# A change to a kernel

A Trainium2 kernel in Tile. Each change is traced through the code before it is run; then its result is given, and at the end why.

## The inputs

From the reference program:

~~~python
D_MODEL = 1024
BATCH = 1
SEQ = 128
DEPTH = 1
DEC_BATCH = 1
DEC_SEQ = 1024
PAST_LEN = 128
GRID_W = 64
HEAD_SIZE = 64
D_RWKV = D_MODEL // 2
N_HEADS_RWKV = D_RWKV // HEAD_SIZE
D_CONV = D_MODEL // 2
CONV_WIDTH = 3
LORA_DECAY = 64
LORA_ICLR = 64
D_FF = 2816
N_DIR = 2
N_MOD = 9
N_NORMS = 6
EPS_RMS = 1e-6
EPS_GN = 64e-5
HALF_STEP = 0.5
D_IN = 4 * D_RWKV + 3 * D_CONV + 2 * D_MODEL
kernel_name = "bidir_rwkv7_shortconv_macaron_prefix_dit_step"
_first_inputs = setup_inputs
_narrow_inputs = setup_inputs
~~~

The reference program's inputs, by name, type and shape:

~~~text
x_prompt: float32 [1, 128, 1024]
x_sample: float32 [1, 1024, 1024]
c: float32 [1, 1024]
state_rwkv: float32 [1, 1, 2, 8, 64, 64]
c_ctx: float32 [1024]
w_mod: float32 [1, 1024, 9216]
b_mod: float32 [1, 9216]
norm_g: float32 [1, 6, 1024]
ffn1_w13: float32 [1, 1024, 5632]
ffn1_w2: float32 [1, 2816, 1024]
ffn2_w13: float32 [1, 1024, 5632]
ffn2_w2: float32 [1, 2816, 1024]
w_in: float32 [1, 1024, 5632]
mu_shift: float32 [1, 2, 2, 1024]
decay_w0: float32 [1, 2, 512]
decay_w1: float32 [1, 2, 1024, 64]
decay_w2: float32 [1, 2, 64, 512]
iclr_a0: float32 [1, 2, 512]
iclr_a1: float32 [1, 2, 1024, 64]
iclr_a2: float32 [1, 2, 64, 512]
k_k: float32 [1, 512]
k_a: float32 [1, 512]
r_k: float32 [1, 8, 64]
gn_gain: float32 [1, 512]
gn_bias: float32 [1, 512]
conv_w: float32 [1, 3, 512]
conv_b: float32 [1, 512]
w_branch_a: float32 [1, 512, 1024]
w_branch_b: float32 [1, 512, 1024]
w_out: float32 [1, 1024, 1024]
~~~

## The kernel

This version passes the check below. Parts that the changes do not touch are left out, as marked.

~~~python
from contextlib import ExitStack
import numpy as np
import concourse.bass as bass
import concourse.tile as tile
from concourse import mybir
from concourse._compat import with_exitstack
F32 = mybir.dt.float32
F32R = mybir.dt.float32r
I32 = mybir.dt.int32
AF = mybir.ActivationFunctionType
ALU = mybir.AluOpType
AX = mybir.AxisListType
PSUM = bass.MemoryType.PSUM
DRAM = bass.MemoryType.DRAM
D = 1024
NCTX = 128
NLAT = 1024
T = NCTX + NLAT
FF = 2816
CDEC = float(np.exp(-0.5))
NT = 3
TW = T // NT
LEAD = 3000
SEGS = [[(0, 128, 0), (128, 384, 1)], [(0, 384, 1)], [(0, 384, 1)]]
C_ID, C_BO, C_MF, C_MB, C_SM, C_SEL, C_ONE, C_E, C_N = 0, 128, 256, 384, 512, 772, 774, 776, 856
# ... lines 26 to 49 left out
def body(ctx: ExitStack, tc: tile.TileContext, I: dict, y_prompt, y_sample, new_state):
    nc = tc.nc
    V, G, S, PE, SP = nc.vector, nc.gpsimd, nc.scalar, nc.tensor, nc.sync
    def pool(stack, name, bufs=1, space=None):
        kw = {} if space is None else {"space": space}
        return stack.enter_context(tc.tile_pool(name=name, bufs=bufs, **kw))
    per = pool(ctx, "per")
# ... lines 57 to 66 left out
        return psp.tile([128, TW], F32, name=name, tag=tag, bufs=1 if tag in ("yy", "oc") else 2)
# ... lines 68 to 71 left out
    ident = cst[:, C_ID:C_ID + 128]
    bones = cst[:, C_BO:C_BO + 128]
    masks = [cst[:, C_MF:C_MF + 128], cst[:, C_MB:C_MB + 128]]
# ... lines 75 to 92 left out
    rkvd = [[dram.tile([128, T], F32, name=f"rkvd{i}_{p}") for p in range(4)] for i in range(3)]
    thd_ = [[[dram.tile([128, T], F32, name=f"thd{d}{i}{p}") for p in range(4)] for i in range(2)] for d in range(2)]
    kkd = [dram.tile([128, T], F32, name=f"kkd{p}") for p in range(4)]
# ... lines 96 to 106 left out
        S.activation(out=hi, in_=src, func=AF.Copy)
        V.tensor_tensor(out=lo, in0=src, in1=hi.bitcast(F32), op=ALU.subtract)
    def load_w(src, nk):
        out = []
        with tc.high_priority(offset=LEAD):
            for k0 in range(0, nk, 4):
                n = min(4, nk - k0)
                st = wp["st"].tile([128, 4, 128], F32, name="wst", tag="wst")
# ... lines 115 to 132 left out
        V.tensor_scalar(out=h, in0=x, scalar1=-0.5, scalar2=None, op0=ALU.mult)
        V.tensor_scalar(out=y.bitcast(I32), in0=x.bitcast(I32), scalar1=1, scalar2=None, op0=ALU.arith_shift_right)
        V.tensor_scalar(out=y.bitcast(I32), in0=y.bitcast(I32), scalar1=-1, scalar2=0x5F3759DF, op0=ALU.mult, op1=ALU.add)
# ... lines 136 to 142 left out
        V.tensor_scalar(out=x, in0=ps[:, :n], scalar1=scale, scalar2=eps, op0=ALU.mult, op1=ALU.add)
        return newton(x, n)
    def compact(sq, n, rhs, nr, scale, eps, tag="sc"):
        ps = psp.tile([128, 16], F32, name="cps", tag=tag, bufs=1 if tag == "oc" else 2)
# ... lines 147 to 150 left out
        ps = psp.tile([128, TW], F32, name="bcps", tag="sc")
# ... lines 152 to 154 left out
        S.activation(out=bc, in_=ps, func=AF.Copy)
# ... lines 156 to 171 left out
    def sq_acc(ssum, src, first, tag="t", eng=G):
# ... lines 173 to 195 left out
    def mod_direct(mp, hc):
        ps = psp.tile([128, 512], F32, name="mps", tag="sq")
        for k0 in range(0, 8, 2):
            st = mp.tile([128, 2, 512], F32, name="wmod", tag="wmod")
# ... lines 200 to 202 left out
        row = mp.tile([2, 512], F32, name="mrow", tag="mst", bufs=3)
        S.activation(out=row, in_=ps[0:2], func=AF.Copy)
        ps = psp.tile([128, 4, 2], F32, name="mpt", tag="sq")
# ... lines 206 to 209 left out
        V.tensor_tensor(out=mod[:, j0:j0 + n], in0=ps, in1=BM[:, j0:j0 + n].unsqueeze(2).to_broadcast([128, n, 2]), op=ALU.add)
    def mod_half(mp, hc):
        acc = [mp.tile([128, 512], F32, name=f"macc{c}", tag=f"macc{c}", bufs=1) for c in range(2)]
        for k in range(8):
            st = mp.tile([128, 512], F32, name="wmod", tag="mst", bufs=3)
# ... lines 215 to 231 left out
    def mod_pre(name, n, jscale):
        t_ = per.tile([128, 8, 2], F32, name="g_" + name)
        V.scalar_tensor_tensor(out=t_, in0=chunk_(jscale), scalar=1.0, in1=ng(n), op0=ALU.add, op1=ALU.mult)
        return t_
    def mod_post(name, n, jgate, f):
        t_ = per.tile([128, 8, 2], F32, name="p_" + name)
        V.scalar_tensor_tensor(out=t_, in0=chunk_(jgate), scalar=f, in1=ng(n), op0=ALU.mult, op1=ALU.mult)
        return t_
    GROUPS = [3] * 6 + [4]
    def ffn(ap_, op_, sp, w13, w2, lead, between, done, each=None):
# ... lines 242 to 244 left out
        for gi, gn in enumerate(GROUPS):
            first, last = gi == 0, gi == len(GROUPS) - 1
            A = {}
# ... lines 248 to 288 left out
    with ExitStack() as ph:
        op_ = pool(ph, "outp", 1)
        sp = pool(ph, "sp", 1)
        with ExitStack() as p0:
            xr_p = pool(p0, "xr", 2)
            mdp = pool(p0, "md", 4)
            X = [[op_.tile([128, TW], F32, name=f"x{k}_{t}", tag=f"o{k}_{t}") for t in range(NT)] for k in range(8)]
            rows = xr_p.tile([16, 128], F32, name="rows0", tag="crow")
# ... lines 297 to 308 left out
            rows = xr_p.tile([128, 128], F32, name="rows2", tag="xrow2", bufs=1)
            r0 = 0
# ... lines 311 to 345 left out
            prenorm(0, [X[k][0] for k in range(8)], bcs[0], g0, chunk_(0))
            for t in (1, 2):
                rs0 = x_third(t)
                prenorm(t, [X[k][t] for k in range(8)], bcast(rs0, sp), g0, chunk_(0))
            ps = psp.tile([128, 128], F32, name="pr2", tag="sc")
            PE.transpose(ps[:, 0:r0], rows[0:r0], ident[0:r0, 0:r0])
            V.tensor_copy(par[:, 128:128 + r0], ps[:, 0:r0])
            for k in range(8):
                for t in range(NT):
                    SP.dma_start(xd[k][t], X[k][t])
# ... lines 356 to 371 left out
    with ExitStack() as ph:
# ... lines 373 to 377 left out
        def rows_of(name, tag, src, k, eng):
            ps = psp.tile([128, 3, 128], F32, name="pfl", tag="sc")
            for i in range(3):
                PE.transpose(ps[:, i], src[:, i * 128:(i + 1) * 128], ident)
            dst = hp.tile([128, 3, 128], F32, name=name, tag=f"{tag}{k}_0")
            if eng is S:
                S.activation(out=dst, in_=ps, func=AF.Copy)
            else:
                V.tensor_copy(dst, ps)
            return dst
        def between(f):
            if f == 1:
                env["p5"] = mod_post("5", 5, 8, 0.5)
        xt, ot = [], []
        def each(m, o):
            a = tmp("of")
            for lo, hi, c in SEGS[2]:
                S.activation(out=a[:, lo:hi], in_=o[:, lo:hi], func=AF.Copy, scale=env["p5"][:, m, c:c + 1])
            ot.append(rows_of("ot", "hl", a, m, V))
# ... lines 397 to 406 stand in the diff
                    x = tmp("xf")
                    SP.dma_start(x, xd[k][2])
                    xt.append(rows_of("xt", "hh", x, k, S))
            postnorm(t, O, ss, env["p5"], False, False, xpool, sp)
            for i in range(3):
                tt = 3 * t + i
                orow = sp.tile([128, D], F32, name="orow", tag="orow", bufs=2)
                for hf in range(2):
                    ps = psp.tile([128, 4, 128], F32, name="pto", tag="sc")
                    for k in range(4):
                        PE.transpose(ps[:, k], O[hf * 4 + k][t][:, i * 128:(i + 1) * 128], ident)
                    S.activation(out=orow[:, hf * 512:(hf + 1) * 512], in_=ps.rearrange("p a b -> p (a b)"), func=AF.Copy)
                SP.dma_start(y_prompt[0] if tt == 0 else y_sample[0, (tt - 1) * 128:tt * 128], orow)
        ffn(ap_, op_, sp, I["ffn2_w13"][0], I["ffn2_w2"][0], [(0, 1), (2,)], between, done, each)
def mixer(nc, tc, pool, env):
    class E:
        pass
    e = E()
    e.__dict__.update(env)
    V, G, S, PE, SP, I = e.V, e.G, e.S, e.PE, e.SP, e.I
    split, load_w, dense, hx, newton, compact = e.split, e.load_w, e.dense, e.hx, e.newton, e.compact
    ident, bones, masks, smask, sel, ones, per = e.ident, e.bones, e.masks, e.smask, e.sel, e.ones, e.per
    unit = e.unit
    rkvd, thd_, kkd, bvd, gd, gad, gbd, yad, cbvd, xd = e.rkvd, e.thd_, e.kkd, e.bvd, e.gd, e.gad, e.gbd, e.yad, e.cbvd, e.xd
    hh, hl = e.hh, e.hl
    dram = e.dram
    def small(name, n):
        return per.tile([128, n], F32, name=name)
    hw0, ha0 = small("hw0", 8), small("ha0", 8)
    V.tensor_scalar(out=hw0, in0=e.W0, scalar1=0.5, scalar2=None, op0=ALU.mult)
    V.tensor_scalar(out=ha0, in0=e.A0, scalar1=0.5, scalar2=None, op0=ALU.mult)
    c1, c0, c02 = small("c1", 4), small("c0", 4), small("c02", 4)
# ... lines 439 to 444 stand in the diff
    cw2, cb2 = small("cw2", 12), small("cb2", 4)
    V.tensor_scalar(out=cw2, in0=e.CW_, scalar1=0.5, scalar2=None, op0=ALU.mult)
    V.tensor_scalar(out=cb2, in0=e.CB_, scalar1=0.5, scalar2=None, op0=ALU.mult)
    w_in = I["w_in"][0]
    NI = 18
    nd = [dram.tile([2, 16, 1024], F32, name=f"nd{i}") for i in range(NI)]
    xdd = [dram.tile([2, 16, 1024], F32, name=f"xdd{i}") for i in range(NI)]
    with ExitStack() as ph:
        st = pool(ph, "scan_static")
        sc = pool(ph, "scan", 1)
        s2 = pool(ph, "scan2", 2)
        q2 = pool(ph, "q2", 2)
        q1 = pool(ph, "q1", 1)
        ps_, tmp = e.psp, e.tmp
        SG = st.tile([128, 4, 65], F32, name="sg")
# ... lines 460 to 470 stand in the diff
            return lst[(cnt[key] - 1) % len(lst)]
        def proj(col, evac, ts=range(NT)):
            w = load_w(w_in[:, col:col + 128], 8)
            for t in ts:
                ps = ps_.tile([128, TW], F32, name="pj", tag="mm")
                dense(ps, w, 8, hx(t))
                evac(t, ps)
        def to_dram(dst, func=AF.Copy, mk=None, **kw):
            def f(t, ps):
                o = mk() if mk else tmp("fso", tag="s")
                S.activation(out=o, in_=ps, func=func, **kw)
                SP.dma_start(dst[:, t * TW:(t + 1) * TW], o)
            return f
        def job_rkv(p, parts=(range(NT),)):
            for ts in parts:
                for i in range(3):
                    proj(i * 512 + p * 128, to_dram(rkvd[i][p]), ts)
        def job_g(p):
            proj(1536 + p * 128, to_dram(gd[p], AF.Tanh, scale=0.5))
        def job_gate(m):
            proj(3584 + m * 128, to_dram(gad[m], AF.Tanh, scale=0.5))
            proj(3584 + 1024 + m * 128, to_dram(gbd[m], AF.Tanh, scale=0.5))
        def job_conv(j):
            u_ = {}
            def ev_cc(t, ps):
                u_[t] = tmp("ccs")
                S.activation(out=u_[t], in_=ps, func=AF.Copy)
            def ev_xc(t, ps):
# ... lines 499 to 501 left out
                S.activation(out=c, in_=u, func=AF.Identity, scale=cw2[:, 4 + j:5 + j], bias=cb2[:, j:j + 1])
                segs = [(0, 1, 128), (128, 4, 64)] if t == 0 else [(0, 6, 64)]
                for o, n, w_ in segs:
                    uu = u[:, o:o + n * w_].rearrange("p (n w) -> p n w", w=w_)
                    cc = c[:, o:o + n * w_].rearrange("p (n w) -> p n w", w=w_)
                    V.scalar_tensor_tensor(out=cc[:, :, 1:], in0=uu[:, :, :w_ - 1], scalar=cw2[:, j:j + 1], in1=cc[:, :, 1:], op0=ALU.mult, op1=ALU.add)
                    V.scalar_tensor_tensor(out=cc[:, :, :w_ - 1], in0=uu[:, :, 1:], scalar=cw2[:, 8 + j:9 + j], in1=cc[:, :, :w_ - 1], op0=ALU.mult, op1=ALU.add)
                u_[t] = c
            def ev_cb(t, ps):
                o = tmp("fso", tag="s")
                V.tensor_tensor(out=o, in0=u_[t], in1=ps, op=ALU.mult)
                SP.dma_start(cbvd[j][:, t * TW:(t + 1) * TW], o)
# ... lines 514 to 516 left out
        def job_lora(d):
            w = s2.tile([128, 8, 128], F32, name="lw", tag="AB0")
            SP.dma_start(w[:, :, 0:64], I["decay_w1"][0, d].rearrange("(k p) m -> p k m", p=128))
            SP.dma_start(w[:, :, 64:128], I["iclr_a1"][0, d].rearrange("(k p) m -> p k m", p=128))
            wb32 = s2.tile([128, 8, 128], F32, name="lwb", tag="AB0")
# ... lines 522 to 524 left out
            wa32 = s2.tile([128, 8, 128], F32, name="lwa", tag="AB1")
            V.tensor_tensor(out=wa32, in0=w, in1=wb32, op=ALU.subtract)
            def parts(src, p0, t0, p1, t1):
                hi, lo = (p0.tile([128, 8, 128], F32R, name="lph", tag=t0), p1.tile([128, 8, 128], F32R, name="lpl", tag=t1))
                split(hi, lo, src)
                return [(hi[:, k], lo[:, k]) for k in range(8)]
            wa = parts(wa32, s2, "S0", s2, "S0")
            wb = parts(wb32, s2, "S1", s2, "S1")
            w2s = s2.tile([128, 8, 128], F32, name="lw2", tag="AB1")
            G.memset(w2s, 0.0)
            SP.dma_start(w2s[0:64, 0:4], I["decay_w2"][0, d].rearrange("r (k m) -> r k m", m=128))
            SP.dma_start(w2s[64:128, 4:8], I["iclr_a2"][0, d].rearrange("r (k m) -> r k m", m=128))
            w2 = parts(w2s, sc, "un", sc, "lm")
            zs = YL
            for t in range(NT):
                ps = ps_.tile([128, TW], F32, name="lz", tag="sc")
                dense(ps, wb, 8, hx(t))
                S.activation(out=zs[:, t * TW:(t + 1) * TW], in_=ps, func=AF.Copy)
            for t in range(NT):
                ps = ps_.tile([128, TW], F32, name="lz", tag="sc")
                dense(ps, wa, 8, hx(t))
                z = tmp("lzs")
                S.activation(out=z, in_=ps, func=AF.Copy)
                for o0, s0, n in shifted(t, d):
                    V.tensor_tensor(out=z[:, o0:o0 + n], in0=z[:, o0:o0 + n], in1=zs[:, s0:s0 + n], op=ALU.add)
# ... lines 550 to 553 left out
                for i in range(2):
                    for p in range(4):
                        ps2 = ps_.tile([128, TW], F32, name="lo2", tag="sq")
                        dense(ps2, [w2[i * 4 + p]], 1, [(zh, zl)])
                        to_dram(thd_[d][i][p], AF.Tanh, mk=lambda: q2.tile([128, 512], F32, name="lfo", tag="bk")[:, :TW], scale=0.5, bias=(hw0, ha0)[i][:, d * 4 + p:d * 4 + p + 1])(t, ps2)
        def shifted(t, d):
            out = []
            for s0, s1 in ((0, NCTX), (NCTX, T)):
                a, b = max(t * TW, s0), min((t + 1) * TW, s1)
                if a >= b:
                    continue
                if d == 0:
                    a = max(a, s0 + 1)
                else:
                    b = min(b, s1 - 1)
                out.append((a - t * TW, a - 1 if d == 0 else a + 1, b - a))
            return out
        def bload(src, t0, n, tag):
            a = q2.tile([128, 256], F32, name=tag, tag=tag)[:, :n]
            SP.dma_start(a, src[:, t0:t0 + n])
            return a
        def stage_a(p, t0, n, zv, z0):
# ... lines 576 to 587 stand in the diff
            S.activation(out=a, in_=k, func=AF.Square, scale=e.KK_[:, p:p + 1])
            rs = compact(a, nt, sel, 2, 1.0, 1e-12, "oc")
            rb = q1.tile([128, 2, 2, 64], F32, name="rb", tag="o2")
            V.tensor_copy(rb[:, :nt], rs.rearrange("p (i h) -> p i h", h=2).unsqueeze(3).to_broadcast([128, nt, 2, 64]))
            ps = ps_.tile([128, 256], F32, name="kkb", tag="oc", bufs=1)[:, :n]
            for i in range(nt):
                PE.transpose(ps[:, i * 128:(i + 1) * 128], rb[:, i].rearrange("p h k -> p (h k)"), ident)
# ... lines 595 to 604 stand in the diff
            G.tensor_tensor(out=b, in0=b, in1=k, op=ALU.mult)
            V.scalar_tensor_tensor(out=b, in0=r, scalar=rk4[:, p:p + 1], in1=b, op0=ALU.mult, op1=ALU.mult)
# ... lines 607 to 613 stand in the diff
            a = q1.tile([128, 256], F32, name=tag, tag=tag)[:, :n]
            SP.dma_start(a, src[:, t0:t0 + n])
            return a
        def zblock(p, b):
            return ZV[b + 1] if b in (1, 2) else ZV[(p % 2) * 4 + (b == 3)]
        def prepare(p, b):
            stage_a(p, NCTX + b * 256, 256, zblock(p, b), 0)
        def operands(p, d, b, A, it):
            stage_b(p, d, NCTX + b * 256, 256, A, 0, it)
        def stage_b(p, d, t0, n, A, s0, it):
# ... lines 624 to 632 stand in the diff
            L = q1.tile([128, 4, 65], F32, name="fl", tag="fl")[:, :nb]
            fl = "p s t -> p (s t)"
            V.tensor_tensor_scan(out=L.rearrange(fl), data0=smask[:, :nb * 65], data1=sg.rearrange(fl), initial=0.0, op0=ALU.mult, op1=ALU.add)
            Fd = q1.tile([128, 4, 65], F32, name="ff", tag="ff")[:, :nb]
            Gd = q1.tile([128, 4, 65], F32, name="gg", tag="gg")[:, :nb]
            S.activation(out=Fd, in_=L, func=AF.Exp, scale=-CDEC)
            S.activation(out=Gd, in_=L, func=AF.Exp, scale=CDEC)
            if d == 0:
# ... lines 641 to 672 stand in the diff
            ps = t_.ap[0][0]
            return bass.AP(tensor=t_.tensor, offset=t_.offset + r * ps, ap=[[4 * ps, 32], [1, n]])
        def solve(A, it):
            un = sc.tile([128, 1152], F32, name="un", tag="un")
            for r in range(4):
                (SP, S)[r % 2].dma_start(lanes(un, r, 1024), nd[it].rearrange("d u x -> (d u) x"))
            Lm = sc.tile([128, 1024], F32, name="lm", tag="lm")
            V.tensor_copy(Lm[0:64].rearrange("p (i j) -> p j i", j=32), un[0:64, 0:1024].rearrange("p (a b) -> p a b", b=32))
            S.activation(out=Lm[64:128], in_=un[64:128, 0:1024], func=AF.Copy)
            V.memset(ap_(Lm, 0, [(33, 32)]), 1.0)
            X8 = sc.tile([128, 320], F32, name="x8", tag="x8")
            S.activation(out=X8.rearrange("p (b x) -> p b x", b=4), in_=unit.unsqueeze(1).to_broadcast([128, 4, 80]), func=AF.Copy)
            RR = sc.tile([128, 48], F32, name="rr", tag="rr")
            def dot(out, a, b, dims):
                n = int(np.prod(dims))
                pv = ap_(un, 0, [(n // int(np.prod(dims[:k + 1])), dims[k]) for k in range(3)])
                V.tensor_tensor(out=pv, in0=a, in1=b, op=ALU.mult)
                V.tensor_reduce(out=out, in_=pv, axis=AX.X, op=ALU.add)
            for m in range(1, 8):
                dot(ap_(X8, m, [(80, 4), (8, 10)]), ap_(Lm, 32 * m, [(264, 4), (0, 10), (1, m + 1)]), ap_(X8, 0, [(80, 4), (8, 10), (1, m + 1)]), (4, 10, m + 1))
            V.tensor_copy(ap_(YS, 0, [(72, 4), (32, 2), (1, 8)]), ap_(X8, 64, [(80, 4), (8, 2), (1, 8)]))
            for B in range(1, 4):
                n, w = 2 * B, 8 * B
                dot(ap_(RR, 0, [(8, n), (1, 8)]), ap_(Lm, 32 * w, [(0, n), (32, 8), (1, w)]), ap_(YS, 0, [(32, n), (0, 8), (1, w)]), (n, 8, w))
                dot(ap_(YS, w, [(32, n), (1, 8)]), ap_(X8, 80 * B, [(0, n), (1, 8), (8, 8)]), ap_(RR, 0, [(8, n), (0, 8), (1, 8)]), (n, 8, 8))
# ... lines 698 to 784 stand in the diff
            tg = oload(gd[p], t0, n, "ok")
            ps = ps_.tile([128, 256], F32, name="gm", tag="oc", bufs=1)[:, :n]
            PE.matmul(ps, bones, y, start=True, stop=True)
            yc = q1.tile([128, 256], F32, name="yc_", tag="o1")[:, :n]
            V.scalar_tensor_tensor(out=yc, in0=ps, scalar=-1.0 / 64, in1=y, op0=ALU.mult, op1=ALU.add)
            a = q1.tile([128, 256], F32, name="ysq", tag="o2")[:, :n]
            S.activation(out=a, in_=yc, func=AF.Square)
            rs = compact(a, nt, sel, 2, 1.0 / 64, 64e-5, "oc")
            rb = q1.tile([128, 2, 2, 64], F32, name="rb2", tag="o3")
            V.tensor_copy(rb[:, :nt], rs.rearrange("p (i h) -> p i h", h=2).unsqueeze(3).to_broadcast([128, nt, 2, 64]))
            ps = ps_.tile([128, 256], F32, name="gv", tag="oc", bufs=1)[:, :n]
            for i in range(nt):
                PE.transpose(ps[:, i * 128:(i + 1) * 128], rb[:, i].rearrange("p h k -> p (h k)"), ident)
            V.tensor_tensor(out=yc, in0=yc, in1=ps, op=ALU.mult)
            V.scalar_tensor_tensor(out=yc, in0=yc, scalar=gg4[:, p:p + 1], in1=bv, op0=ALU.mult, op1=ALU.add)
            o = q1.tile([128, 256], F32, name="yo", tag="o4")[:, :n]
            V.scalar_tensor_tensor(out=o, in0=tg, scalar=1.0, in1=yc, op0=ALU.add, op1=ALU.mult)
            SP.dma_start(yad[p][:, t0:t0 + n], o)
# ... lines 803 to 836 stand in the diff
                        c = i if d == 0 else 1 - i
# ... lines 838 to 852 stand in the diff
            job_lora(0)
            job_lora(1)
        items = [(p, q) for p in range(4) for q in range(4)] + [(4, 0), (4, 1)]
        fill = {0: [(job_rkv, 1), (job_g, 0)], 1: [(job_rkv, 2), (job_conv, 0)], 2: [(job_rkv, 3), (job_g, 1)],
                3: [(job_g, 2), (job_conv, 1)], 4: [(job_g, 3), (job_conv, 2)], 5: [(job_conv, 3), (job_gate, 0)],
                6: [(job_gate, 1)], 7: [(job_gate, 2)], 8: [(job_gate, 3)], 9: [(job_gate, 4)]}
        late = (5, 6, 7)
        A = {}
        def front(i):
            p, q = items[i]
            A[i] = item_bufs()
            if p < 4:
                operands(p, 0, q, A[i], i)
                operands(p, 1, 3 - q, A[i], i)
            else:
                for pp in range(2):
                    for d in range(2):
                        stage_b(2 * q + pp, d, 0, 128, A[i], 2 * pp, i)
        def ahead(i):
# ... lines 872 to 874 left out
            if p == 4:
                for pp in range(2):
                    stage_a(2 * q + pp, 0, 128, ZV[q], 2 * pp)
            elif q == 0:
                prepare(p, 0)
                prepare(p, 3)
            elif q == 1:
# ... lines 882 to 889 left out
        with chain():
            front(0)
            solve(A[0], 0)
        with beside():
            ahead(1)
        for i, (p, q) in enumerate(items):
            with chain():
                if i + 1 < NI:
                    front(i + 1)
                if p < 4:
                    seq_latent(p, q, A[i], A.get(i + 1) if q < 3 else None)
                else:
                    seq_ctx(q, A[i])
                if i + 1 < NI:
                    solve(A[i + 1], i + 1)
# ... lines 905 to 919 left out
        for nm, src in (("a", yad), ("b", cbvd)):
# ... lines 921 to 985 left out
~~~

## The check

Each version is built for the chip and then run in the instruction-level simulator with its race detector on. The run must end, and the outputs must be finite and agree with the reference within bounds. A version can fail by a data race, a semaphore race, a deadlock, NaN or inf, wrong values, a read of memory that it has not written, or a refusal by the build. The simulator fills memory that was never written with NaN and refuses most reads of bytes that still belong to an earlier tile. Tile gives a tile its slot at its first write; tiles of one tag take their slots in the order in which the code first writes them, while other ready work may be reordered; a deadlock over slots is found when the kernel is built.

## Change 1, to the kernel above

~~~diff
--- before.py
+++ after.py
@@ -397,10 +397,15 @@
         def done(t, O, ss):
             if t == 2:
                 rs = compact(ss, 3, ones, 1, 1.0 / D, 1e-6)
-                for k in range(8):
+                for k in (5, 0, 6, 1, 2, 7, 3, 4):
                     for i in range(3):
-                        V.scalar_tensor_tensor(out=ot[k][:, i], in0=ot[k][:, i], scalar=rs[:, i:i + 1], in1=xt[k][:, i], op0=ALU.mult, op1=ALU.add)
-                    (SP, S)[k % 2].dma_start(y_sample[0, 640:1024, k * 128:(k + 1) * 128].rearrange("(i p) m -> p i m", p=128), ot[k])
+                        if k < 5:
+                            V.scalar_tensor_tensor(out=ot[k][:, i], in0=ot[k][:, i], scalar=rs[:, i:i + 1], in1=xt[k][:, i], op0=ALU.mult, op1=ALU.add)
+                        else:
+                            S.activation(out=ot[k][:, i], in_=ot[k][:, i], func=AF.Copy, scale=rs[:, i:i + 1])
+                    if k >= 5:
+                        G.tensor_tensor(out=ot[k], in0=ot[k], in1=xt[k], op=ALU.add)
+                    SP.dma_start(y_sample[0, 640:1024, k * 128:(k + 1) * 128].rearrange("(i p) m -> p i m", p=128), ot[k])
                 return
             if t == 0:
                 for k in range(8):
@@ -439,6 +444,13 @@
     V.tensor_scalar(out=c1, in0=e.KA_, scalar1=0.5, scalar2=None, op0=ALU.mult)
     V.tensor_scalar(out=c0, in0=e.KA_, scalar1=-0.5, scalar2=1.0, op0=ALU.mult, op1=ALU.add)
     V.tensor_scalar(out=c02, in0=c0, scalar1=2.0, scalar2=None, op0=ALU.mult)
+    fa2, fb2 = ([small(f"{n}{x}", 4) for x in range(2)] for n in ("fa", "fb"))
+    for x in range(2):
+        V.memset(fa2[x], -0.5)
+        V.memset(fb2[x], -0.5)
+        kr = slice(64 - 64 * x, 128 - 64 * x)
+        V.tensor_copy(fa2[x][kr], c1[kr])
+        V.tensor_copy(fb2[x][kr], c0[kr])
     rk4, gg4, gb4 = small("rk4", 4), small("gg4", 4), small("gb4", 4)
     for dst, src in ((rk4, e.RK_), (gg4, e.GG_), (gb4, e.GB_)):
         V.tensor_scalar(out=dst, in0=src, scalar1=0.25, scalar2=None, op0=ALU.mult)
@@ -460,11 +472,11 @@
         YS = st.tile([128, 256], F32, name="ys")
         YL = st.tile([128, T], F32, name="yl")
         ZV = [st.tile([128, 4, 128], F32, name=f"zv{i}") for i in range(6)]
-        RZ = [st.tile([128, 128], F32, name=f"rz{i}") for i in range(2)]
         UB = [st.tile([128, 128], F32, name=f"ub{i}") for i in range(5)]
         G.memset(SG[:, :, 0:1], 0.0)
-        for t_ in ZV + RZ + UB + [YS]:
+        for t_ in UB + [YS]:
             G.memset(t_, 0.0)
+        HR = [slice(0, 64), slice(64, 128)]
         cnt = {"u": 0}
         def rot(lst, key):
             cnt[key] += 1
@@ -576,12 +588,7 @@
             nt, nb = n // 128, n // 64
             r = oload(rkvd[0][p], t0, n, "or")
             k = oload(rkvd[1][p], t0, n, "ok")
-            v = q1.tile([128, 320], F32, name="lv", tag="lv")
-            if t0 == 0:
-                SP.dma_start(v[:, 0:64], rkvd[2][p][:, 0:64])
-                SP.dma_start(v[:, 64:64 + n], rkvd[2][p][:, 0:n])
-            else:
-                SP.dma_start(v[:, 0:64 + n], rkvd[2][p][:, t0 - 64:t0 + n])
+            v = oload(rkvd[2][p], t0, n, "lv")
             ti0 = oload(thd_[0][1][p], t0, n, "od")
             ti1 = oload(thd_[1][1][p], t0, n, "oi")
             a = q1.tile([128, 256], F32, name="sa", tag="o1")[:, :n]
@@ -595,10 +602,13 @@
             kk = q1.tile([128, 256], F32, name="kkn", tag="o3")[:, :n]
             V.scalar_tensor_tensor(out=kk, in0=k, scalar=e.KK_[:, p:p + 1], in1=ps, op0=ALU.mult, op1=ALU.mult)
             SP.dma_start(kkd[p][:, t0:t0 + n], kk)
-            ps = ps_.tile([128, 4, 128], F32, name="vt", tag="oc", bufs=1)
+            ps = ps_.tile([128, 4, 64], F32, name="vt", tag="oc", bufs=1)
             for i in range(nb):
-                PE.transpose(ps[:, i], v[:, i * 64:i * 64 + 128], ident)
-            S.activation(out=zv[64:128, z0:z0 + nb], in_=ps[64:128, 0:nb], func=AF.Copy)
+                for h in range(2):
+                    hr, kr = HR[h], HR[1 - h]
+                    PE.matmul(ps[kr, i], v[hr, i * 64:i * 64 + 64], ident[hr, hr], start=True, stop=True)
+            for h in range(2):
+                S.activation(out=zv[HR[1 - h], z0:z0 + nb, HR[h]], in_=ps[HR[1 - h], 0:nb], func=AF.Copy)
             b = q1.tile([128, 256], F32, name="sb", tag="o4")[:, :n]
             G.tensor_tensor(out=b, in0=ti0, in1=ti1, op=ALU.add)
             V.tensor_scalar(out=b, in0=b, scalar1=c1[:, p:p + 1], scalar2=c02[:, p:p + 1], op0=ALU.mult, op1=ALU.add)
@@ -607,7 +617,7 @@
             ps = ps_.tile([128, 256], F32, name="bon", tag="oc", bufs=1)[:, :n]
             PE.matmul(ps, bones, b, start=True, stop=True)
             o = q1.tile([128, 256], F32, name="bvo", tag="o1")[:, :n]
-            V.tensor_tensor(out=o, in0=v[:, 64:64 + n], in1=ps, op=ALU.mult)
+            V.tensor_tensor(out=o, in0=v, in1=ps, op=ALU.mult)
             S.activation(out=o, in_=o, func=AF.Identity, bias=gb4[:, p:p + 1])
             SP.dma_start(bvd[p][:, t0:t0 + n], o)
         def oload(src, t0, n, tag):
@@ -624,9 +634,12 @@
             nb = n // 64
             td = bload(thd_[d][0][p], t0, n, "ld")
             r = bload(rkvd[0][p], t0, n, "lr")
-            k = bload(rkvd[1][p], t0, n, "lk")
             ti = bload(thd_[d][1][p], t0, n, "li")
-            kk = bload(kkd[p], t0, n, "lkk")
+            kw = q2.tile([128, 2, 256], F32, name="lkw", tag="lkw")[:, :, :n]
+            for h in range(2):
+                hr = slice(64 * h, 64 * h + 64)
+                SP.dma_start(kw[hr, h], kkd[p][hr, t0:t0 + n])
+                SP.dma_start(kw[hr, 1 - h], rkvd[1][p][hr, t0:t0 + n])
             c3 = "p (s t) -> p s t"
             sg = SG[:, :nb]
             V.tensor_scalar(out=sg[:, :, 1:65], in0=td.rearrange(c3, t=64), scalar1=0.5, scalar2=0.5, op0=ALU.mult, op1=ALU.add)
@@ -641,32 +654,36 @@
                 fa, fr, fb = Fd[:, :, 0:64], Fd[:, :, 1:65], Gd[:, :, 1:65]
             else:
                 fa, fr, fb = Gd[:, :, 1:65], Gd[:, :, 0:64], Fd[:, :, 0:64]
-            AR, BT, FT, Sb = A["AR"][d], A["BT"][d], A["FT"][d], A["S"][d]
-            G.tensor_copy(FT[:, s0:s0 + nb], Fd[:, :, 64])
-            V.tensor_tensor(out=AR[:, s0:s0 + nb, 0:64], in0=kk.rearrange(c3, t=64), in1=fa, op=ALU.mult)
-            V.tensor_tensor(out=AR[:, s0:s0 + nb, 64:128], in0=r.rearrange(c3, t=64), in1=fr, op=ALU.mult)
-            BK = q2.tile([128, 4, 128], F32, name="bk", tag="bk")[:, :nb]
-            a = q1.tile([128, 256], F32, name="kka", tag="kka")[:, :n]
-            V.scalar_tensor_tensor(out=a, in0=ti, scalar=1.0, in1=kk, op0=ALU.add, op1=ALU.mult)
-            V.scalar_tensor_tensor(out=BK[:, :, 0:64], in0=a.rearrange(c3, t=64), scalar=-0.5, in1=fb, op0=ALU.mult, op1=ALU.mult)
-            b = q1.tile([128, 256], F32, name="kd", tag="kka")[:, :n]
-            V.tensor_scalar(out=b, in0=ti, scalar1=c1[:, p:p + 1], scalar2=c0[:, p:p + 1], op0=ALU.mult, op1=ALU.add)
-            V.tensor_tensor(out=b, in0=b, in1=k, op=ALU.mult)
-            V.tensor_tensor(out=BK[:, :, 64:128], in0=b.rearrange(c3, t=64), in1=fb, op=ALU.mult)
+            E, TT, BT, FT = A["E"][d], A["T"][d], A["BT"][d], A["FT"][d]
+            S.activation(out=FT[:, s0:s0 + nb], in_=Fd[:, :, 64], func=AF.Copy)
+            BK = q2.tile([128, 4, 2, 64], F32, name="bk", tag="bk")[:, :nb]
+            X = q1.tile([128, 2, 256], F32, name="kka", tag="kka")[:, :, :n]
+            for x in range(2):
+                V.tensor_scalar(out=X[:, x], in0=ti, scalar1=fa2[x][:, p:p + 1], scalar2=fb2[x][:, p:p + 1], op0=ALU.mult, op1=ALU.add)
+            V.tensor_tensor(out=X, in0=X, in1=kw, op=ALU.mult)
+            V.tensor_tensor(out=BK, in0=X.rearrange("p x (s t) -> p s x t", t=64), in1=fb.unsqueeze(2).to_broadcast([128, nb, 2, 64]), op=ALU.mult)
+            for h in range(2):
+                hr = slice(64 * h, 64 * h + 64)
+                V.tensor_tensor(out=E[hr, s0:s0 + nb, h, 0:64], in0=kw[hr, h].rearrange(c3, t=64), in1=fa[hr], op=ALU.mult)
+                V.tensor_tensor(out=E[hr, s0:s0 + nb, h, 64:128], in0=r[hr].rearrange(c3, t=64), in1=fr[hr], op=ALU.mult)
+            mk = masks[d].unsqueeze(1).to_broadcast([128, nb, 128])
             for h in range(2):
                 ps = ps_.tile([128, 4, 128], F32, name="scr", tag="sc")
-                hr = slice(64 * h, 64 * h + 64)
+                hr, kr = slice(64 * h, 64 * h + 64), slice(64 - 64 * h, 128 - 64 * h)
                 for i in range(nb):
-                    PE.matmul(ps[:, i], BK[hr, i], AR[hr, s0 + i], start=True, stop=True)
-                V.tensor_tensor(out=Sb[:, s0:s0 + nb, h], in0=ps[:, :nb], in1=masks[d].unsqueeze(1).to_broadcast([128, nb, 128]), op=ALU.mult)
-            ndv = nd[it].rearrange("d (s h b) (i j) -> d b i (s h) j", s=4, h=2, i=32)
-            for b_ in range(2):
-                cr = slice(32 * b_, 32 * b_ + 32)
-                SP.dma_start(ndv[d, b_, :, s0 * 2:(s0 + nb) * 2], Sb[cr, s0:s0 + nb, :, cr].rearrange("p s h t -> p (s h) t"))
+                    PE.matmul(ps[:, i], BK[hr, i].rearrange("p x t -> p (x t)"), E[hr, s0 + i, h], start=True, stop=True)
+                V.tensor_tensor(out=TT[hr, s0:s0 + nb], in0=ps[hr, :nb], in1=mk[hr], op=ALU.mult)
+                V.tensor_tensor(out=E[kr, s0:s0 + nb, h], in0=ps[kr, :nb], in1=mk[kr], op=ALU.mult)
+            ndv = nd[it].rearrange("d (s h b) (i j) -> d b h i s j", s=4, h=2, i=32)
+            for h in range(2):
+                for b_ in range(2):
+                    SP.dma_start(ndv[d, b_, h, :, s0:s0 + nb], TT[quad(h, b_), s0:s0 + nb, 32 * b_:32 * b_ + 32])
             ps = ps_.tile([128, 4, 128], F32, name="bkt", tag="sc")
             for i in range(nb):
-                PE.transpose(ps[:, i], BK[:, i], ident)
+                PE.transpose(ps[:, i], BK[:, i].rearrange("p x t -> p (x t)"), ident)
             S.activation(out=BT[:, s0:s0 + nb], in_=ps[:, :nb], func=AF.Copy)
+        def quad(h, b):
+            return slice(64 * h + 32 * b, 64 * h + 32 * b + 32)
         def ap_(t_, off, dims):
             return bass.AP(tensor=t_.tensor, offset=t_.offset + off, ap=[list(t_.ap[0])] + [list(x) for x in dims])
         def lanes(t_, r, n):
@@ -698,87 +715,98 @@
             for r in range(4):
                 (SP, S)[r % 2].dma_start(xdd[it].rearrange("d u (b r x) -> (d u) b r x", b=4, r=4)[:, :, r],
                                          lanes(YS, r, 256).rearrange("p (b x) -> p b x", b=4))
-            xv = xdd[it].rearrange("d (s h b) (i j) -> d b i (s h) j", s=4, h=2, i=32)
-            S0, S1 = A["S"]
-            def blk(Sb, r, c):
-                return Sb[32 * r:32 * r + 32, :, :, 32 * c:32 * c + 32].rearrange("p s h t -> p (s h) t")
-            TB, PBs = ([un[0:64, o + 256 * d:o + 256 * d + 256].rearrange("p (u t) -> p u t", t=32) for d in range(2)] for o in (0, 512))
-            SP.dma_start(blk(S0, 0, 0), xv[0, 0])
-            S.dma_start(TB[1][32:64], xv[1, 1])
-            SP.dma_start(TB[1][0:32], xv[1, 0])
-            S.dma_start(blk(S0, 1, 1), xv[0, 1])
-            ps = ps_.tile([128, 8, 32], F32, name="trx", tag="sq")
-            for u in range(8):
-                PE.transpose(ps[0:32, u], blk(S0, 0, 0)[:, u], ident[0:32, 0:32])
-            S.activation(out=TB[0][0:32], in_=ps[0:32], func=AF.Copy)
-            for b_ in range(2):
-                cr = slice(32 * b_, 32 * b_ + 32)
-                ps = ps_.tile([128, 8, 32], F32, name="trx", tag="sq")
-                for u in range(8):
-                    PE.matmul(ps[cr, u], TB[1][cr, u], ident[cr, cr], start=True, stop=True)
-                if b_:
-                    V.tensor_copy(blk(S1, b_, b_), ps[cr])
+            xv = xdd[it].rearrange("d (s h b) (i j) -> d b h i s j", s=4, h=2, i=32)
+            T0, T1 = A["T"]
+            def blk(t_, h, r, c):
+                return t_[quad(h, r), :, 32 * c:32 * c + 32]
+            TB, PB = ([un[:, o + 128 * d:o + 128 * d + 128].rearrange("p (s t) -> p s t", t=32) for d in range(2)] for o in (0, 256))
+            PB = PB[0]
+            for h in range(2):
+                (SP, S)[h].dma_start(blk(T0, h, 0, 0), xv[0, 0, h])
+                (SP, S)[h].dma_start(TB[1][quad(h, 1)], xv[1, 1, h])
+                (SP, S)[h].dma_start(TB[1][quad(h, 0)], xv[1, 0, h])
+                (SP, S)[h].dma_start(blk(T0, h, 1, 1), xv[0, 1, h])
+            ps = ps_.tile([128, 2, 4, 32], F32, name="trx", tag="sq")
+            for s in range(4):
+                for h in range(2):
+                    q = quad(h, 0)
+                    PE.matmul(ps[q, 0, s], blk(T0, h, 0, 0)[:, s], ident[q, q], start=True, stop=True)
+            S.activation(out=TB[0][quad(0, 0)], in_=ps[quad(0, 0), 0], func=AF.Copy)
+            V.tensor_copy(TB[0][quad(1, 0)], ps[quad(1, 0), 0])
+            for s in range(4):
+                for h in range(2):
+                    for b_ in (1, 0):
+                        q = quad(h, b_)
+                        PE.matmul(ps[q, 1, s], TB[1][q, s], ident[q, q], start=True, stop=True)
+            for b_ in (0, 1):
+                S.activation(out=blk(T1, 0, b_, b_), in_=ps[quad(0, b_), 1], func=AF.Copy)
+                V.tensor_copy(blk(T1, 1, b_, b_), ps[quad(1, b_), 1])
+            ps = ps_.tile([128, 4, 32], F32, name="l64", tag="sq")
+            order = [(d, h, d, 1 - d) for d in range(2) for h in range(2)]
+            for s in range(4):
+                for d, h, b0, b1 in order:
+                    PE.matmul(ps[quad(h, b1), s], blk(A["T"][d], h, b0, b1)[:, s], TB[d][quad(h, b0), s], start=True, stop=True)
+            S.activation(out=PB, in_=ps, func=AF.Copy)
+            ps2 = ps_.tile([128, 4, 32], F32, name="l64b", tag="sq")
+            for s in range(4):
+                for d, h, b0, b1 in order:
+                    PE.matmul(ps2[quad(h, b0), s], PB[quad(h, b1), s], blk(A["T"][d], h, b1, b1)[:, s], start=True, stop=True)
+            for d, h, b0, b1 in order:
+                if h:
+                    V.tensor_copy(blk(A["T"][d], h, b0, b1), ps2[quad(h, b0)])
                 else:
-                    S.activation(out=blk(S1, b_, b_), in_=ps[cr], func=AF.Copy)
-            for d in range(2):
-                b0, b1 = (0, 1) if d == 0 else (1, 0)
-                r0, r1 = slice(32 * b0, 32 * b0 + 32), slice(32 * b1, 32 * b1 + 32)
-                Sb = A["S"][d]
-                ps = ps_.tile([128, 8, 32], F32, name="l64", tag="sq")
-                for u in range(8):
-                    PE.matmul(ps[r1, u], Sb[r0, u // 2, u % 2, r1], TB[d][r0, u], start=True, stop=True)
-                PB = PBs[d]
-                S.activation(out=PB[r1], in_=ps[r1], func=AF.Copy)
-                ps2 = ps_.tile([128, 8, 32], F32, name="l64b", tag="sq")
-                for u in range(8):
-                    PE.matmul(ps2[r0, u], PB[r1, u], Sb[r1, u // 2, u % 2, r1], start=True, stop=True)
-                V.tensor_copy(blk(Sb, b0, b1), ps2[r0])
-        def step(d, A, s, zv, zs, U, Ff, ydst, first):
-            Sb, AR, BT = A["S"][d], A["AR"][d], A["BT"][d]
-            sq = ps_.tile([128, 512], F32, name="sq", tag="sq")
-            if U is not None:
-                PE.matmul(sq[0:64, 0:128], AR[:, s, 0:64], U, start=True, stop=False)
+                    S.activation(out=blk(A["T"][d], h, b0, b1), in_=ps2[quad(h, b0)], func=AF.Copy)
+        def cell(w, s, h):
+            return w[HR[h], s, HR[h]]
+        def put(w, s):
+            return [cell(w, s, h) for h in range(2)]
+        def spare():
+            u = rot(UB, "u")
+            return [u[HR[h], HR[h]] for h in range(2)], u
+        def move(src, dst):
+            S.activation(out=dst[0], in_=src[0], func=AF.Copy)
+            V.tensor_copy(dst[1], src[1])
+        def step(d, A, s, w, Ff, ydst, first, dst):
+            E, TT, BT = A["E"][d], A["T"][d], A["BT"][d]
+            sq = ps_.tile([128, 192], F32, name="sq", tag="sq")
+            yp = ps_.tile([128, 64], F32, name="yp", tag="yy", bufs=1)
+            W = [w[:, s, HR[h]] for h in range(2)]
             for h in range(2):
-                PE.matmul(sq[0:64, 64 * h:64 * h + 64], Sb[:, s, h, 0:64], zv[:, zs, 64 * h:64 * h + 64], start=(U is None and h == 0), stop=(h == 1))
-            rz = RZ[d]
-            S.activation(out=rz[0:64], in_=sq[0:64, 0:128], func=AF.Copy)
+                PE.matmul(sq[HR[h], 0:64], E[:, s, h, 0:64], W[h], start=True, stop=True)
+            if dst:
+                for h in range(2):
+                    if Ff is None:
+                        S.activation(out=dst[h], in_=W[h][HR[h]], func=AF.Copy)
+                    else:
+                        S.activation(out=dst[h], in_=W[h][HR[h]], func=AF.Copy, scale=Ff[HR[h]])
+            rz = q2.tile([128, 64], F32, name="rz", tag=f"rz{d}")
+            S.activation(out=rz, in_=sq[:, 0:64], func=AF.Copy)
             for h in range(2):
-                PE.matmul(sq[0:64, 128 + 64 * h:192 + 64 * h], Sb[:, s, h, 0:64], rz[:, 64 * h:64 * h + 64], start=(h == 0), stop=(h == 1))
-            Z = q2.tile([128, 128], F32, name="z", tag=f"z{d}")
-            G.tensor_copy(Z[64:128], zv[64:128, zs])
-            V.tensor_copy(Z[0:64], sq[0:64, 128:256])
+                PE.matmul(yp[HR[h]], W[h], E[:, s, h, 64:128], start=True, stop=False)
             for h in range(2):
-                PE.matmul(sq[64 * h:64 * h + 64, 256:320], BT[:, s, 64 * h:64 * h + 64], Z[:, 64 * h:64 * h + 64], start=True, stop=True)
-            Un = rot(UB, "u")
-            if U is not None and Ff is not None:
-                UF = q2.tile([128, 128], F32, name="uf", tag="uf")
-                S.activation(out=UF, in_=U, func=AF.Copy, scale=Ff)
-            else:
-                UF = U
+                PE.matmul(sq[HR[h], 64:128], TT[HR[h], s, 0:64], rz[HR[h]], start=True, stop=True)
             for h in range(2):
-                hr = slice(64 * h, 64 * h + 64)
-                dl = sq[hr, 256:320]
-                if UF is None:
-                    V.tensor_scalar(out=Un[hr, hr], in0=dl, scalar1=Ff[hr], scalar2=None, op0=ALU.mult)
-                elif Ff is None:
-                    V.tensor_tensor(out=Un[hr, hr], in0=dl, in1=UF[hr, hr], op=ALU.add)
-                else:
-                    V.scalar_tensor_tensor(out=Un[hr, hr], in0=dl, scalar=Ff[hr], in1=UF[hr, hr], op0=ALU.mult, op1=ALU.add)
-            yp = ps_.tile([128, 64], F32, name="yp", tag="yy", bufs=1)
-            if U is not None:
-                PE.matmul(yp, U, AR[:, s, 64:128], start=True, stop=False)
+                V.tensor_copy(W[h][HR[h]], sq[HR[h], 64:128])
+            if dst:
+                for h in range(2):
+                    PE.matmul(sq[HR[h], 128:192], BT[:, s, HR[h]], W[h], start=True, stop=True)
+                for h in range(2):
+                    dl = sq[HR[h], 128:192]
+                    if Ff is None:
+                        V.tensor_tensor(out=dst[h], in0=dl, in1=dst[h], op=ALU.add)
+                    else:
+                        V.scalar_tensor_tensor(out=dst[h], in0=dl, scalar=Ff[HR[h]], in1=dst[h], op0=ALU.mult, op1=ALU.add)
             for h in range(2):
-                PE.matmul(yp[64 * h:64 * h + 64], Z[:, 64 * h:64 * h + 64], Sb[:, s, h, 64:128], start=(U is None), stop=True)
+                PE.matmul(yp[HR[h]], W[h][HR[h]], TT[HR[h], s, 64:128], start=False, stop=True)
             if first:
                 S.activation(out=ydst, in_=yp, func=AF.Copy)
             else:
                 V.tensor_tensor(out=ydst, in0=ydst, in1=yp, op=ALU.add)
-            return Un
         def item_bufs():
             ab = [s2.tile([128, 2, 4, 128], F32, name=f"ab{d}", tag=f"AB{d}") for d in range(2)]
-            return {"AR": [t_[:, 0] for t_ in ab], "BT": [t_[:, 1] for t_ in ab],
+            return {"T": [t_[:, 0] for t_ in ab], "BT": [t_[:, 1] for t_ in ab],
                     "FT": [s2.tile([128, 4], F32, name=f"ft{d}", tag=f"FT{d}") for d in range(2)],
-                    "S": [s2.tile([128, 4, 2, 128], F32, name=f"s{d}", tag=f"S{d}") for d in range(2)]}
+                    "E": [s2.tile([128, 4, 2, 128], F32, name=f"e{d}", tag=f"S{d}") for d in range(2)]}
         def finish(p, t0, n, y):
             nt = n // 128
             bv = oload(bvd[p], t0, n, "or")
@@ -803,34 +831,44 @@
         def init_state(p, A):
             stt = q1.tile([128, 2, 64], F32, name="sti", tag="sti")
             SP.dma_start(stt, I["state_rwkv"][0, 0, :, 2 * p:2 * p + 2].rearrange("d h v k -> (h v) d k"))
-            U = []
             for d in range(2):
                 ps = ps_.tile([128, 64], F32, name="u0", tag="sq")
                 for h in range(2):
-                    PE.matmul(ps[64 * h:64 * h + 64], stt[:, d], ident[:, 64 * h:64 * h + 64], start=True, stop=True)
-                u = rot(UB, "u")
+                    PE.matmul(ps[HR[h]], stt[:, d], ident[:, HR[h]], start=True, stop=True)
+                u = put(zblock(p, 3 * d), 3 * d)
                 for h in range(2):
-                    hr = slice(64 * h, 64 * h + 64)
                     if d == 0:
-                        V.tensor_copy(u[hr, hr], ps[hr])
+                        V.tensor_copy(u[h], ps[HR[h]])
                     else:
-                        V.tensor_scalar(out=u[hr, hr], in0=ps[hr], scalar1=A["FT"][1][hr, 3:4], scalar2=None, op0=ALU.mult)
-                U.append(u)
-            return U
+                        V.tensor_scalar(out=u[h], in0=ps[HR[h]], scalar1=A["FT"][1][HR[h], 3:4], scalar2=None, op0=ALU.mult)
         state = {}
         def seq_latent(p, q, A, nxt):
+            blocks = [zblock(p, q), zblock(p, 3 - q)]
             if q == 0:
-                state["U"] = init_state(p, A)
-            U = state["U"]
+                init_state(p, A)
+            if q == 2:
+                for d in range(2):
+                    move(state[d], put(blocks[d], 3 * d))
             for i in range(4):
-                c = 4 * q + i
-                U[0] = step(0, A, i, zblock(p, q), i, U[0], A["FT"][0][:, i:i + 1], YL[:, c * 64:(c + 1) * 64], q < 2)
-                s = 3 - i
-                c = 4 * (3 - q) + s
-                Ff = A["FT"][1][:, s - 1:s] if s else (nxt["FT"][1][:, 3:4] if nxt else None)
-                U[1] = step(1, A, s, zblock(p, 3 - q), s, U[1], Ff, YL[:, c * 64:(c + 1) * 64], q < 2)
+                for d in range(2):
+                    s = (i, 3 - i)[d]
+                    b = (q, 3 - q)[d]
+                    c = 4 * b + s
+                    if d == 0:
+                        Ff = A["FT"][0][:, i:i + 1]
+                    else:
+                        Ff = A["FT"][1][:, s - 1:s] if s else (nxt["FT"][1][:, 3:4] if nxt else None)
+                    if i < 3:
+                        dst = put(blocks[d], (i + 1, s - 1)[d])
+                    elif q == 3:
+                        dst = None
+                    elif q == 1:
+                        dst = state[d] = spare()[0]
+                    else:
+                        dst = put(zblock(p, (b + 1, b - 1)[d]), 3 * d)
+                    step(d, A, s, blocks[d], Ff, YL[:, c * 64:(c + 1) * 64], q < 2, dst)
         def seq_ctx(q, A):
-            U = [[None, None], [None, None]]
+            U = {}
             for i in range(2):
                 for pp in range(2):
                     for d in range(2):
@@ -838,15 +876,20 @@
                         s = 2 * pp + c
                         Ff = A["FT"][0][:, s:s + 1] if d == 0 else (A["FT"][1][:, s - 1:s] if c == 1 else None)
                         y0 = (2 * q + pp) * 128 + c * 64
-                        U[pp][d] = step(d, A, s, ZV[q], s, U[pp][d], Ff, YL[:, y0:y0 + 64], i == 0)
+                        if i:
+                            move(U[pp, d][0], put(ZV[q], s))
+                        else:
+                            for u in put(ZV[q], s):
+                                V.memset(u, 0.0)
+                        U[pp, d] = spare()
+                        step(d, A, s, ZV[q], Ff, YL[:, y0:y0 + 64], i == 0, U[pp, d][0])
             for pp in range(2):
                 for d in range(2):
                     ps = ps_.tile([128, 128], F32, name="sf", tag="sq")
-                    PE.transpose(ps, U[pp][d], ident)
+                    PE.transpose(ps, U[pp, d][1], ident)
                     o = q1.tile([128, 64], F32, name="sfo", tag="sti")
                     for h in range(2):
-                        hr = slice(64 * h, 64 * h + 64)
-                        V.tensor_copy(o[hr], ps[hr, hr])
+                        V.tensor_copy(o[HR[h]], ps[HR[h], HR[h]])
                     SP.dma_start(e.new_state[0, 0, d, 4 * q + 2 * pp:4 * q + 2 * pp + 2].rearrange("h v k -> (h v) k"), o)
         job_rkv(0, ((0, 1), (2,)))
         with tc.high_priority(offset=20000):
~~~

### Trace

1. Hunks in order.
- `done`: new `k` order; for k ≥ 5 a ScalarE scale, then a GpSimd add on `ot[k]`, `xt[k]`; stores on SP only.
- New `fa2`, `fb2` [128,4] in `per`, built from `c1`, `c0`.
- `RZ` is removed, the `ZV` memset is removed, `HR` is added.
- `stage_a`: `v` comes from `oload`; PSUM `vt` [128,4,64], tag "oc", is written by 64×64 matmuls and copied crosswise into `zv`.
- `stage_b`: `kw` [128,2,256] tag "lkw"; `X`; `BK` [128,4,2,64]; `E`, `TT`; four DMAs to `nd`.
- `solve` tail: quadrant matmuls into `trx`, `l64`, `l64b` (tag "sq").
- `step`: state is kept inside `ZV`; `sq` [128,192], `yp`, `rz` tags rz0/rz1.
- `init_state`, `seq_latent`, `seq_ctx`: use `put`, `move`, `spare`.

2. `done`. `ot[k]` and `xt[k]` come from `hp.tile` and `rs` from `newton`, so GpSimd touches SBUF only. For k=5, `S.activation(... scale=rs[:, i:i + 1])` runs for i=0..2, then `G.tensor_tensor(... op=ALU.add)` gives ot·rs + xt, the old formula. The tuple (5,0,6,1,2,7,3,4) holds each of 0..7 once.

3. `fa2`/`fb2`. x=0 has `kr`=64:128 set to c1/c0, and partitions 0:64 hold -0.5. x=1 is the mirror. `kw[hr, h]` is kk and `kw[hr, 1 - h]` is k. On partitions 0:64, X[:,0] = (-0.5·ti - 0.5)·kk and X[:,1] = (c1·ti + c0)·k, the old `a` and `b` terms. On partitions 64:128 the two swap. All four quarters of `kw` are written by the four DMAs.

4. Is `ZV` read unwritten now that its memset is gone? `stage_a` writes `zv[HR[1 - h], z0:z0 + nb, HR[h]]`, the off-diagonal cells. `W[h] = w[:, s, HR[h]]` also reads the diagonal cell.
- q=0: `init_state` writes `put(ZV[4p'], 0)` and `put(ZV[4p'+1], 3)`, p' = p%2, which are the cells for i=0.
- i<3: `dst` writes slot i+1 or s-1, which the next trip reads.
- q=0, i=3: `dst` is block 1 slot 0 (`ZV[2]`) and block 2 slot 3 (`ZV[3]`), read at q=1, i=0.
- q=1, i=3: the state goes to `spare()`, because d=1 still uses `ZV[2]` slot 0. `move` at q=2 restores it.
- q=2, i=3: `dst` is block 3 slot 0 and block 0 slot 3. At q=3, i=3, `dst` is None.
- `seq_ctx`: at i=0 `V.memset(u, 0.0)` writes the cell, and at i=1 `move` does.
Every diagonal cell has a writer ahead of its read. The `prepare` calls for blocks 1 and 2 lie in the omitted lines 882 to 889.

5. `spare` rotation over five `UB`. In `seq_ctx` eight are taken: n..n+3 at i=0, then n+4, n, n+1, n+2 at i=1. Each reused buffer belonged to a pair whose `move` was already issued one trip earlier. The final four are distinct, and `UB` off-diagonals stay at the zero from `G.memset(t_, 0.0)`.

6. `vt` in `stage_a`. The tile is 4·64·4 = 1024 bytes per partition, so it fits one bank.
- i=0, h=0: `PE.matmul(ps[kr, i], v[hr, ...], ident[hr, hr])` has rows 0:64 and outputs to partitions 64:128.
- i=0, h=1: rows 64:128, output partitions 0:64.
- i=1..3 repeat the alternation.
These are two different row tiles writing one bank, with no reader between them and therefore no wait. The Trainium skill, "PSUM — Partial Sum Buffer", quotes the vendor that different row tiles may not access one bank at once and that software must synchronise them. It reports the measured collision for one bank × quadrant. Here h=0 writes quadrants 2,3 and h=1 writes quadrants 0,1, so the measured case is not met. The broader per-bank statement is met. Tile gives two TensorE writes queue order only. The old `scr` loop gave each `h` its own `ps` tile, and the new code keeps that.

7. `E`, `TT`. For h=0 the output of `scr` has partitions 0:64 as b-rows, going to `TT[hr]`. Partitions 64:128 are k-rows, going to `E[kr, :, h]`. For h=1 the swap of step 3 puts the b-rows on 64:128, which equals `hr`. `E[:, s, h]` is then written on `hr` by the two products and on `kr` by the masked scores. That matches `W[h]`: state on `HR[h]`, v on `HR[1 - h]`. `mk[hr]` for h=1 applies mask rows 64:128 to b-rows. This is right only if the two mask halves agree; the constant's builder is omitted.

8. `trx` [128,2,4,32], 1024 bytes, one bank.
- First loop: tiles at (0,0) and (64,64) alternate for s=0..3.
- ScalarE reads quadrant 0 and VectorE reads quadrant 2; Tile serialises same-bank pairs within a tensor.
- Second loop: q = 32:64, 0:32, 96:128, 64:96. That is four row tiles into the same bank, each in its own quadrant. Start partition 96 is among the legal positions 0/32/64/96.
- `start=True` clears bits only, and each matmul overwrites its own columns.
`TB[1]` has all four quadrants written by DMA. `TB[0]` has quadrants 0 and 2 written, and d=0 reads `quad(h, 0)` only.

9. `l64`: `order` = (0,0,0,1), (0,1,0,1), (1,0,1,0), (1,1,1,0). Row quadrants are 0,2,1,3 and output quadrants are 1,3,0,2. All 128 partitions are written before `S.activation(out=PB, in_=ps)`. The single `PB` at `un` columns 256:384 is clear of `TB` at 0:256. `l64b` has rows 1,3,0,2 and outputs 0,2,1,3. Each output quadrant always comes from one row tile, yet four row tiles share the bank unsynchronised.

10. `step`, bank `sq`. Columns 0:64 use full 128 rows. Columns 64:128 come from `TT[HR[h], s, 0:64]` with `rz[HR[h]]`: tiles (0,0) and (64,64) issued back to back into one bank, on disjoint quadrants. Both are ordered after the first pair through the ScalarE copy into `rz`. `TT[..., 0:64]` holds three blocks from `solve` and a fourth from the masked product, so it is fully written.

11. `yp` group. h=0 with `start=True` clears quadrants 0,1, and h=1 clears quadrants 2,3, so neither clears the other's bits. The closing matmuls accumulate with 64-row tiles. They read `W[h][HR[h]]` after `V.tensor_copy`, which must follow the opening matmuls' full-row reads of `W[h]`. The last pair again puts two row tiles in one bank. The copy into `dst` reads the state before it is overwritten, and Tile tracks that hazard.

12. Space. `lkw` is 2 KiB × 2 and replaces `lk` plus `lkk` of the same total. `kka` grows by 1 KiB. `RZ`, `z0`, `z1`, `uf` and 256 bytes of `lv` go away. The PSUM tags are unchanged, and `yp` is released by the `ydst` read within each step.

13. Weighing. Apart from the omitted `prepare` calls of step 4, initialisation, indices and accumulation bits close on printed lines. One point stays open: steps 6, 8, 9, 10 and 11 issue matmuls from different row tiles into a single PSUM tile with queue order only. The version before avoided this by using separate tiles. The first occurrence is `vt` in `stage_a`, in the earliest `prepare`, on every schedule. The quadrants are disjoint, so a check by bank × quadrant would accept it, while a check by bank would report it. The mask halves are a lesser, later risk of wrong values. The forecast is a PSUM bank conflict at `vt`, with a pass as the close alternative.

Verdict before the run: it fails with a data race (chance of passing: 45 in 100).

### Result

The version passed the check.

## Why change 1 passed

A near version failed with a data race:

~~~text
PsumBankConflict: PSUM bank conflict (core 0): PE WRITE(yp_22481) and the earlier PE WRITE(yp_22481) both use PSUM bank 4, partitions 0-31, and nothing orders them: the earlier instruction is PE instruction #11612 and engine PE is only synchronized with PE instructions through #11611. PSUM collision: two Tensor Engine matmuls from different row tiles (stationary operands at SBUF partitions 64 and 0, tiling mode 64x64) write the same PSUM bank quadrant (partitions 0-63 and 0-63) without ordering. The PE array runs different row tiles of one tiling mode concurrently; on trn2 this is NRT error 1004 (PSUM_COLLISION) at 4 or more fp32 columns per matmul and silently wrong sums at 1-2 columns.
[cut]
~~~

From that version to this one (the hunks that bear on the fault; 2 others are left out):

~~~diff
--- before.py
+++ after.py
@@ -767,13 +767,12 @@
             S.activation(out=dst[0], in_=src[0], func=AF.Copy)
             V.tensor_copy(dst[1], src[1])
-        def step(d, A, s, w, U, Ff, ydst, first, dst):
+        def step(d, A, s, w, Ff, ydst, first, dst):
             E, TT, BT = A["E"][d], A["T"][d], A["BT"][d]
             sq = ps_.tile([128, 192], F32, name="sq", tag="sq")
             yp = ps_.tile([128, 64], F32, name="yp", tag="yy", bufs=1)
-            rows = [slice(0, 128)] * 2 if U else HR[::-1]
             W = [w[:, s, HR[h]] for h in range(2)]
             for h in range(2):
-                PE.matmul(sq[HR[h], 0:64], E[rows[h], s, h, 0:64], W[h][rows[h]], start=True, stop=True)
-            if U and dst:
+                PE.matmul(sq[HR[h], 0:64], E[:, s, h, 0:64], W[h], start=True, stop=True)
+            if dst:
                 for h in range(2):
                     if Ff is None:
@@ -784,5 +783,5 @@
             S.activation(out=rz, in_=sq[:, 0:64], func=AF.Copy)
             for h in range(2):
-                PE.matmul(yp[HR[h]], W[h][rows[h]], E[rows[h], s, h, 64:128], start=True, stop=False)
+                PE.matmul(yp[HR[h]], W[h], E[:, s, h, 64:128], start=True, stop=False)
             for h in range(2):
                 PE.matmul(sq[HR[h], 64:128], TT[HR[h], s, 0:64], rz[HR[h]], start=True, stop=True)
@@ -882,6 +879,9 @@
                         if i:
                             move(U[pp, d][0], put(ZV[q], s))
+                        else:
+                            for u in put(ZV[q], s):
+                                V.memset(u, 0.0)
                         U[pp, d] = spare()
-                        step(d, A, s, ZV[q], i > 0, Ff, YL[:, y0:y0 + 64], i == 0, U[pp, d][0])
+                        step(d, A, s, ZV[q], Ff, YL[:, y0:y0 + 64], i == 0, U[pp, d][0])
             for pp in range(2):
                 for d in range(2):
~~~

The rule is bank × quadrant. The message names two matmuls "from different row tiles" of one tiling mode that "write the same PSUM bank quadrant". The Trainium skill, "PSUM — Partial Sum Buffer", measures that case; the vendor sentence it quotes is wider, per bank, and the passing run shows the checker did not apply it. In `vt`, `trx`, `l64`, `l64b` and `sq`, each quadrant is written by one row tile per tiling mode.

The weak place is `yp`, where an opening and a closing matmul share partitions `HR[h]`. Here `PE.matmul(yp[HR[h]], W[h], E[:, s, h, 64:128], start=True, stop=False)` uses all 128 rows, and only the closer `W[h][HR[h]]` is a 64×64 tile, so each quadrant sees one 64×64 row tile.

The near version set `rows = ... HR[::-1]` on the first `seq_ctx` trip. For h=0 the opener then sat at partition 64 and the closer at partition 0, both writing partitions 0-63. The message gives those numbers, and no other pair of `yp` writers has them, so this is the pair. The new `V.memset(u, 0.0)` zeroes the state cells, so the full-row opener reads written data and adds nothing from them.

Whether per-bank sharing on disjoint quadrants is safe on the chip is not run.

The trace in hindsight. Step 13 went wrong: "The forecast is a PSUM bank conflict at `vt`". Step 6 had already found that h=0 writes quadrants 2,3 and h=1 quadrants 0,1, "so the measured case is not met". Step 13 named both readings of the check and leaned, without evidence, to the per-bank one, ranking the vendor's wide sentence above the measured bank × quadrant condition. The quadrant maps in steps 6, 8, 9 and 10 are correct and all show one row tile per quadrant and mode.

Step 11 reached `yp` but noted only "two row tiles in one bank". It did not compare the opener's rows with the closer's on one quadrant; `W[h]` against `W[h][HR[h]]` closes that risk.

Step 13's "The version before avoided this by using separate tiles" is only partly true: it holds for the old `scr`, `trx`, `l64` and `l64b`, while the old `vt` and `step` used 128-row operands. The contrast proves no fault. The second suspicion, the mask halves in step 7, did not appear: the values passed. Step 4 names a wrong tile: at q=1, i=3 the d=1 step works on block 2, so the cell still in use is `ZV[3]` slot 0, not `ZV[2]` slot 0; its conclusion about `spare()` stands.

To carry over. When a change puts 32- or 64-row matmuls into a shared PSUM tile, list for each quadrant of the bank the start partitions and tiling mode of every writer, opening and closing matmuls of an accumulation group included. The collision reported here needs two different row tiles of one mode on the same quadrant with nothing ordering them.
